# A change to a kernel

A Trainium2 kernel in Tile for eight cores. Each change is traced through the code before it is run; then its result is given, and at the end why.

## The inputs

From the reference program:

~~~python
D_MODEL = 1024
BATCH = 1
SEQ = 1024
DEPTH = 1
CHUNK = 64
N_META = 16
Q_BLOCK = 128
EPS = 1e-6
NEG_INF = -1e30
ROPE_BASE = 10000.0
FOX_HEADS = 8
FOX_HEAD_DIM = D_MODEL // (2 * FOX_HEADS)
FOX_WIDTH = FOX_HEADS * FOX_HEAD_DIM
MLA_HEADS = 8
MLA_NOPE_DIM = 64
MLA_ROPE_DIM = 32
MLA_V_DIM = D_MODEL // (2 * MLA_HEADS)
MLA_Q_RANK = D_MODEL // 4
MLA_KV_RANK = D_MODEL // 8
MLA_QK_DIM = MLA_NOPE_DIM + MLA_ROPE_DIM
MLA_WIDTH = MLA_HEADS * MLA_V_DIM
D_MIX = FOX_WIDTH + MLA_WIDTH
IN_SPLITS = (FOX_WIDTH, FOX_WIDTH, FOX_WIDTH, FOX_HEADS, FOX_WIDTH,
             MLA_Q_RANK, MLA_KV_RANK, MLA_ROPE_DIM, MLA_WIDTH)
D_IN = sum(IN_SPLITS)
kernel_name = "hybrid_fox_mla_parallel_heads"
_drawn_inputs = setup_float32
def setup_float32(seed: int = 0) -> dict:
    key = jax.random.key(0)
    ks = jax.random.split(key, 14)
    n = jax.random.normal
    f32 = jnp.float32
    return {
        "x": n(ks[0], (BATCH, SEQ, D_MODEL), f32),
        "meta": n(ks[1], (N_META, D_MODEL), f32),
        "norm_pre": 1.0 + 0.05 * n(ks[2], (DEPTH, D_MODEL), f32),
        "norm_post": 1.0 + 0.05 * n(ks[3], (DEPTH, D_MODEL), f32),
        "w_in": n(ks[4], (DEPTH, D_MODEL, D_IN), f32) * D_MODEL ** -0.5,
        "b_f": 2.0 + 0.5 * n(ks[5], (DEPTH, FOX_HEADS), f32),
        "q_norm": 1.0 + 0.05 * n(ks[6], (DEPTH, MLA_Q_RANK), f32),
        "w_uq": n(ks[7], (DEPTH, MLA_Q_RANK, MLA_HEADS * MLA_QK_DIM), f32) * MLA_Q_RANK ** -0.5,
        "kv_norm": 1.0 + 0.05 * n(ks[8], (DEPTH, MLA_KV_RANK), f32),
        "w_ukv": n(ks[9], (DEPTH, MLA_KV_RANK, MLA_HEADS * (MLA_NOPE_DIM + MLA_V_DIM)), f32) * MLA_KV_RANK ** -0.5,
        "w_out": n(ks[10], (DEPTH, D_MIX, D_MODEL), f32) * D_MIX ** -0.5,
    }
def setup_float32(seed=0):
    import zlib
    import numpy as np
    out = dict(_drawn_inputs(seed))
    spreads = {}
    factors = {'q_norm': 5.054, 'kv_norm': 3.14}
    for name, (base, spread) in spreads.items():
        noise = np.random.default_rng([zlib.crc32(name.encode()), seed]).standard_normal(out[name].shape)
        drawn = base * np.exp(spread * noise) if base else spread * noise
        out[name] = __import__('jax').numpy.asarray(drawn.astype(out[name].dtype))
    for name, factor in factors.items():
        out[name] = (out[name] * factor).astype(out[name].dtype)
    return out
def setup_inputs():
    return {k: jnp.asarray(v).astype(jnp.bfloat16) for k, v in setup_float32(0).items()}
~~~

## The kernel

This version passes the check below. Lines that stand in the diff are not repeated here, as marked.

~~~python
import numpy as np
import ml_dtypes
from concourse import mybir
import concourse.bass as bass
from concourse.masks import make_identity
BF = mybir.dt.bfloat16
F32 = mybir.dt.float32
A = mybir.AluOpType
AF = mybir.ActivationFunctionType
X = mybir.AxisListType.X
PSUM = bass.MemoryType.PSUM
NEG = -1e30
EPS = 1e-6
def input_shard_spec():
    return {}
def _consts():
    p = np.arange(128)
    bf = ml_dtypes.bfloat16
    triS = np.where(p[None, :] > p[:, None], NEG, 0.0)
    triT = triS.T
    mlaS = np.where((p[None, :] >= 64) & (p[:, None] < 64), NEG, 0.0)
    mlaT = mlaS.T
    upper = (p[:, None] <= p[None, :])
    group = ((p[:, None] % 32) == (p[None, :] % 32))
    metacol = (p < 16)[:, None]
    cb = np.concatenate([triS, triT, mlaS, mlaT, upper, group, metacol], axis=1).astype(bf)
    pos = np.concatenate([np.arange(1024) + 16, np.minimum(p, 15)]).astype(np.float32)
    inv = np.float32(10000.0) ** (-np.arange(0, 32, 2, dtype=np.float32) / np.float32(32))
    ang = pos[:, None] * inv[None, :].astype(np.float32)
    rope = np.concatenate([np.cos(ang), np.sin(ang)], axis=1).astype(np.float32)
    return cb, rope
def kernel(tc, ins, outs):
    nc = tc.nc
    cb_np, rope_np = _consts()
    ALL = [list(range(8))]
    x = ins["x"][0]
    w_in = ins["w_in"][0].rearrange("(k p) c -> p k c", p=128)
# ... lines 38 to 44 stand in the diff
        xTm = pool.tile([128, 8, 128], BF, name="xTm")
        g8 = pool.tile([8, 128], BF, name="g8")
        nc.sync.dma_start(out=g8[:], in_=ins["norm_pre"][0].rearrange("(k p) -> k p", p=128))
# ... lines 48 to 72 stand in the diff
        wlat = pool.tile([128, 8, 416], BF, name="wlat")
        nc.sync.dma_start(out=wlat[:], in_=w_in[:, :, 2056:2472])
        cb_d = nc.inline_tensor(cb_np)
        cb = pool.tile([128, 769], BF, name="cb")
        nc.sync.dma_start(out=cb[:], in_=cb_d[:, :])
        triS, triT, mlaS, mlaT = (cb[:, 128 * n:128 * n + 128] for n in range(4))
        bfb = pool.tile([128, 1], BF, name="bfb")
        nc.sync.dma_start(out=bfb[:], in_=ins["b_f"][0:1, bass.ds(pid, 1)].partition_broadcast(128))
        norms = pool.tile([128, 3], BF, name="norms")
        nc.sync.dma_start(out=norms[:, 0:2], in_=ins["q_norm"][0].rearrange("(k p) -> p k", p=128))
        nc.sync.dma_start(out=norms[:, 2:3], in_=ins["kv_norm"][0].rearrange("(k p) -> p k", p=128))
        rope_d = nc.inline_tensor(rope_np)
        rope_own = pool.tile([128, 32], F32, name="rope_own")
        nc.sync.dma_start(out=rope_own[:], in_=rope_d[bass.ds(pid * 128, 128), :])
        rope_meta = pool.tile([128, 32], F32, name="rope_meta")
        nc.sync.dma_start(out=rope_meta[:], in_=rope_d[1024:1152, :])
        wukv = pool.tile([128, 1024], BF, name="wukv")
        nc.sync.dma_start(out=wukv[:], in_=ins["w_ukv"][0])
        wuq = pool.tile([128, 2, 768], BF, name="wuq")
        nc.sync.dma_start(out=wuq[:], in_=ins["w_uq"][0].rearrange("(k p) c -> p k c", p=128))
        wukv_own = pool.tile([128, 128], BF, name="wukv_own")
        nc.sync.dma_start(out=wukv_own[:], in_=ins["w_ukv"][0][:, bass.ds(pid * 128, 128)])
        wout = pool.tile([128, 8, 1024], BF, name="wout")
        gpost = pool.tile([128, 256], BF, name="gpost")
        xres = pool.tile([128, 4, 256], BF, name="xres")
        def late_loads():
            for n in range(2):
                nc.sync.dma_start(out=wout[64 * n:64 * n + 64, :, :],
                                  in_=ins["w_out"][0][512 * n:512 * n + 512, :].rearrange("(r p) c -> p r c", p=64))
            xv = x.rearrange("(q t) d -> t q d", q=4)
            for g in range(4):
                nc.sync.dma_start(out=gpost[32 * g:32 * g + 32, :],
                                  in_=ins["norm_post"][0, 256 * g:256 * g + 256].partition_broadcast(32))
                nc.sync.dma_start(out=xres[32 * g:32 * g + 32, :, :],
                                  in_=xv[bass.ds(pid * 32, 32), :, 256 * g:256 * g + 256])
        eps = pool.tile([128, 1], F32, name="eps")
        nc.vector.memset(eps[:], EPS)
        onec = pool.tile([128, 1], BF, name="onec")
        nc.vector.memset(onec[:], 1.0)
        one32 = pool.tile([128, 1], F32, name="one32")
# ... lines 113 to 119 stand in the diff
        pay = pool.tile([128, 8, 322], BF, name="pay")
# ... lines 121 to 128 stand in the diff
        ones32 = pool.tile([128, 128], F32, name="ones32")
        nc.gpsimd.memset(ones32[:], 1.0)
        ones32 = ones32[:]
        mcol = {}
        for h in ("fox", "mla"):
            mcol[h] = pool.tile([128, 8, 3], F32, name=f"mcol_{h}")
            nc.gpsimd.memset(mcol[h][:], -3e38)
        kn = pool.tile([128, 8, 97], BF, name="kn")
        nc.gpsimd.memset(kn[:, :, 96:97], 1.0)
        nc.gpsimd.memset(pay[:].bitcast(F32), 0.0)
        nc.gpsimd.memset(pay[:, :, 320:321], 1.0)
        upper_t = pool.tile([128, 257], F32, name="upper_t")
        nc.gpsimd.tensor_copy(upper_t[:], cb[:, 512:769])
        upper, group, mcolmask = upper_t[:, 0:128], upper_t[:, 128:256], upper_t[:, 256:257]
        knm = pool.tile([128, 97], BF, name="knm")
        Vm = pool.tile([128, 65], BF, name="Vm")
        kTm = pool.tile([128, 128], BF, name="kTm")
        for dst in (V[:, 8, 64:65], knm[:, 96:97], Vm[:, 64:65]):
            nc.gpsimd.tensor_copy(dst, mcolmask)
        norm32 = pool.tile([128, 3], F32, name="norm32")
        nc.gpsimd.tensor_copy(norm32[:], norms[:])
        bf32 = pool.tile([128, 1], F32, name="bf32")
        nc.gpsimd.tensor_copy(bf32[:], bfb[:])
        def col(ap, n):
            return ap.rearrange("p (k o) -> p k o", o=1).broadcast_to([128, ap.shape[1], n])
        wn = pool.tile([128, 8, 193], BF, name="wn")
# ... lines 155 to 162 stand in the diff
        z = pool.tile([128, 9], F32, name="z")
        gates = pool.tile([128, 8, 128], F32, name="gates")
        gE = pool.tile([128, 8, 128], F32, name="gE")
        gs = pool.tile([128, 8, 128], BF, name="gs")
        rbs = pool.tile([128, 1152], F32, name="rbs")
        def blk(t):
            return xTm[:] if t == 8 else xT[:, :, 128 * t:128 * t + 128]
        def rstd(dst, src, n):
# ... lines 171 to 192 stand in the diff
            rstd(rr, ss[:, 0:n], 1024)
# ... lines 194 to 213 stand in the diff
        def silu(t0, n):
            gh = gE[:, t0:t0 + n, :]
            nc.gpsimd.tensor_scalar(gh, gates[:, t0:t0 + n, :], -1.0, 80.0, A.mult, A.min)
            nc.scalar.activation(gh, gh, AF.Exp)
# ... lines 218 to 231 stand in the diff
        nc.vector.scalar_tensor_tensor(nz[:], z[:], -1.0, z[:], A.mult, A.min)
        nc.scalar.activation(nz[:], nz[:], AF.Exp)
        nc.scalar.activation(nz[:], nz[:], AF.Ln, bias=one32[:])
        nc.vector.scalar_tensor_tensor(lf[:], z[:], 0.0, nz[:], A.min, A.subtract)
        nc.vector.tensor_tensor(lf[:, 0:1], lf[:, 0:1], mcolmask, A.mult)
# ... lines 237 to 257 stand in the diff
                nn = 128 * len(tiles)
                if c == 0:
                    nc.scalar.copy(kT[64:67, 512 * c:512 * c + nn], cr[0:3, 0:nn])
                else:
                    nc.vector.tensor_copy(kT[64:67, 512 * c:512 * c + nn], cr[0:3, 0:nn])
        ownG = pool.tile([128, 8, 128], BF, name="ownG")
        nc.vector.tensor_tensor(ownG[:], xT[:, :, bass.ds(dpid * 128, 128)], col(gpre[:], 128), A.mult)
        rown = pool.tile([128, 1], F32, name="rown")
# ... lines 266 to 272 stand in the diff
        def rope(dst, src, tab, nh, scl, eng=None):
            eng = eng or nc.vector
            c = tab[:, 0:16].rearrange("p (o f) -> p o f", o=1).broadcast_to([128, nh, 16])
            s = tab[:, 16:32].rearrange("p (o f) -> p o f", o=1).broadcast_to([128, nh, 16])
            tmp = rot.tile([128, nh, 64], F32, name="rp", tag=f"rp{nh}", bufs=2)
            for o, (xs, t) in enumerate((((0, 16), c), ((16, 32), s), ((0, 16), s), ((16, 32), c))):
                if scl is None:
                    eng.tensor_tensor(tmp[:, :, 16 * o:16 * o + 16], src[:, :, xs[0]:xs[1]], t, A.mult)
                else:
# ... lines 282 to 359 stand in the diff
            if h == "fox":
                return kT[0:rows, 128 * j:128 * j + 128]
            return kTm[0:rows, :] if j == 8 else e[0:rows, j, 128:256]
        def v_of(h, j):
            if h == "fox":
                return V[:, j, :]
            return Vm[:] if j == 8 else e[:, j, 256:321]
        def kspan(h, j0, j1, rows):
            if h == "fox":
# ... lines 369 to 442 stand in the diff
            nc.vector.tensor_copy(mt[:].rearrange("p s f -> p (s f)"), tp2[:, 0:256])
            em = rot.tile([128, 8, 32], BF, name="em", tag="em", bufs=2)
            with tc.collective(replica_groups=ALL, shared_outs=[em[:]], sems=1) as cc:
                (s0,) = cc.sems
                inc = cc.remote_dma_broadcast_einops(em[:], mt[:], remote_sem=s0, rearrange="R P S F -> S P R F")
# ... lines 448 to 454 stand in the diff
                                     start=(rr_ == 0), stop=(rr_ == 7), tile_position=(0, 32 * g))
# ... lines 456 to 462 stand in the diff
            t1 = rot.tile([128, 256], F32, name="t1", tag="t1", bufs=2)
            nc.vector.scalar_tensor_tensor(t1[:], yp[:, 0:256], r1[:, 0:1], gpost[:], A.mult, A.mult)
            yo = rot.tile([128, 256], BF, name="yo", tag="yo", bufs=2)
            nc.vector.tensor_tensor(yo[:], t1[:], xres[:, p, :], A.add)
            yg = rot.tile([128, 8, 256], BF, name="yg", tag="yg", bufs=2)
            with tc.collective(replica_groups=ALL, shared_outs=[yg[:]], sems=1) as cc:
                (s0,) = cc.sems
                inc = cc.remote_dma_broadcast_einops(yg[:], yo[:], remote_sem=s0, repeat="R p f -> S p R f")
                cc.wait_inc(s0, inc, acquire=[yg[:]])
# ... lines 472 to 516 stand in the diff
~~~

## The check

Each version is built for the chip and then run in the instruction-level simulator with its race detector on. The run must end, and the outputs must be finite and agree with the reference within bounds. A version can fail by a data race, a semaphore race, a deadlock, NaN or inf, wrong values, a read of memory that it has not written, or a refusal by the build. The simulator fills memory that was never written with NaN and refuses most reads of bytes that still belong to an earlier tile. Tile gives a tile its slot at its first write; tiles of one tag take their slots in the order in which the code first writes them, while other ready work may be reordered; a deadlock over slots is found when the kernel is built. The race detector takes semaphore waits and drains, with what follows from them, as order. Queue order serves between TensorE's matmuls and transposes, except in the row-tile case below; on another engine it does not order a compute instruction's write after an earlier compute instruction's read, whatever the distance. It also counts as data races, when nothing orders them, two engines on one PSUM bank and 32-partition quadrant, reads included; two matmuls from different row tiles of one tiling mode into one bank and quadrant; and two Pool instructions in which different Q7 cores both read or both write the same 16 partitions, the cores being counted from each operand's start partition. A wait on an engine's compute instruction covers its earlier compute instructions. Most reads of SBUF or PSUM bytes last written under another tensor's name are refused, padding included.

## Change 1, to the kernel above

~~~diff
--- before.py
+++ after.py
@@ -38,7 +38,8 @@
     nc.scalar.preload_act_table_set("natural_log_exp_and_others")
     with tc.tile_pool(name="sb", bufs=1) as pool, \
             tc.tile_pool(name="rot", bufs=3) as rot, \
-            tc.tile_pool(name="pp", bufs=1, space=PSUM) as pp:
+            tc.tile_pool(name="pp", bufs=1, space=PSUM) as pp, \
+            tc.manual_schedule():
         def bank(tag, bufs, dt=F32, n=512):
             return pp.tile([128, n], dt, name=tag, tag=tag, bufs=bufs)
         xT = pool.tile([128, 8, 1024], BF, name="xT")
@@ -48,25 +49,27 @@
         def load_x(t0, t1):
             nc.sync.dma_start_transpose(out=xT[:, :, 128 * t0:128 * t1], in_=x[128 * t0:128 * t1, :])
         load_x(0, 1)
-        apid = nc.scalar.partition_id()
-        dpid = nc.vector.partition_id()
-        wqk_raw = pool.tile([128, 8, 128], BF, name="wqk_raw")
-        wn_raw = pool.tile([128, 8, 193], BF, name="wn_raw")
-        def load_w(dst, off, n=64):
-            nc.scalar.dma_start(out=dst, in_=w_in[:, :, bass.ds(apid * n + off, n)])
-        load_w(wqk_raw[:, :, 0:64], 0)
-        load_w(wqk_raw[:, :, 64:128], 512)
-        load_w(wn_raw[:, :, 0:64], 1024)
-        load_w(wn_raw[:, :, 64:128], 1544)
-        load_w(wn_raw[:, :, 128:192], 2472)
-        load_w(wn_raw[:, :, 192:193], 1536, 1)
         ident_t = pool.tile([128, 128], BF, name="ident")
         make_identity(nc, ident_t[:])
         ident = ident_t[:]
-        for t in range(1, 4):
-            load_x(t, t + 1)
+        apid = nc.scalar.partition_id()
+        dpid = nc.vector.partition_id()
+        gpid = nc.gpsimd.partition_id()
+        wqk_raw = pool.tile([128, 8, 128], BF, name="wqk_raw")
+        wn_raw = pool.tile([128, 8, 193], BF, name="wn_raw")
+        def load_w(eng, i, dst, off, n=64):
+            eng.dma_start(out=dst, in_=w_in[:, :, bass.ds(i * n + off, n)])
+        load_w(nc.scalar, apid, wqk_raw[:, :, 0:64], 0)
+        load_w(nc.scalar, apid, wqk_raw[:, :, 64:128], 512)
+        load_w(nc.scalar, apid, wn_raw[:, :, 0:64], 1024)
+        load_x(1, 2)
+        load_x(2, 3)
+        load_w(nc.gpsimd, gpid, wn_raw[:, :, 192:193], 1536, 1)
+        load_w(nc.gpsimd, gpid, wn_raw[:, :, 64:128], 1544)
+        load_w(nc.gpsimd, gpid, wn_raw[:, :, 128:192], 2472)
         nc.vector.memset(xTm[:].bitcast(F32), 0.0)
         nc.sync.dma_start_transpose(out=xTm[:, :, 0:16], in_=ins["meta"][:, :])
+        load_x(3, 4)
         load_x(4, 6)
         load_x(6, 8)
         pid = nc.sync.partition_id()
@@ -113,7 +116,7 @@
         nc.vector.memset(one32[:], 1.0)
         ones9 = pool.tile([128, 9], F32, name="ones9")
         nc.vector.memset(ones9[:], 1.0)
-        gps0 = pp.tile([128, 8], BF, name="gps0", tag="C", bufs=2)
+        gps0 = pp.tile([128, 8], BF, name="gps0", tag="C", bufs=1)
         nc.tensor.transpose(gps0[:], g8[:], ident_t[0:8, 0:8])
         gpre = pool.tile([128, 8], BF, name="gpre")
         nc.vector.tensor_copy(gpre[:], gps0[:])
@@ -121,8 +124,8 @@
         qT = pool.tile([128, 1024], BF, name="qT")
         kT = pool.tile([128, 1152], BF, name="kT")
         nc.gpsimd.memset(qT[64:128, :].bitcast(F32), 0.0)
+        nc.gpsimd.memset(kT[64:128, :].bitcast(F32), 0.0)
         nc.gpsimd.memset(qT[64:67, :], 1.0)
-        nc.gpsimd.memset(kT[64:128, :].bitcast(F32), 0.0)
         nc.gpsimd.memset(kT[96:97, 0:1040], 1.0)
         V = pool.tile([128, 9, 65], BF, name="V")
         nc.gpsimd.memset(V[:, 0:8, 64:65], 1.0)
@@ -155,8 +158,14 @@
         wqk = pool.tile([128, 8, 128], BF, name="wqk")
         nc.vector.scalar_tensor_tensor(wqk[:, :, 0:64], wqk_raw[:, :, 0:64], 0.125, col(gpre[:], 64), A.mult, A.mult)
         nc.vector.tensor_tensor(wqk[:, :, 64:128], wqk_raw[:, :, 64:128], col(gpre[:], 64), A.mult)
-        for c0, c1 in ((0, 64), (64, 128), (128, 193)):
+        def fold_wn(c0, c1):
             nc.vector.tensor_tensor(wn[:, :, c0:c1], wn_raw[:, :, c0:c1], col(gpre[:], c1 - c0), A.mult)
+        junkw = pool.tile([128, 512], BF, name="junkw")
+        nc.vector.memset(junkw[:].bitcast(F32), 0.0)
+        def warm(n, w=512):
+            ps = bank("O", 1)
+            for _ in range(n):
+                nc.tensor.matmul(ps[:, 0:w], lhsT=junkw[:, 0:128], rhs=junkw[:, 0:w], start=True, stop=True)
         r = pool.tile([128, 9], F32, name="r")
         rh = pool.tile([128, 9], BF, name="rh")
         rl = pool.tile([128, 9], BF, name="rl")
@@ -171,22 +180,16 @@
             nc.scalar.activation(dst, src, AF.Ln, bias=eps[:], scale=1.0 / n)
             nc.scalar.activation(dst, dst, AF.Exp, scale=-0.5)
         def project(t0, n):
-            qk = bank("A", 3)
-            nat = bank("B", 3)
-            ss = bank("C", 2)
+            qk = bank("A", 4)
+            ss = bank("C", 1)
             for u in range(n):
                 src = blk(t0 + u)
                 sq = rot.tile([128, 8, 128], BF, name="sq", tag="sq", bufs=4)
-                if (t0 + u) % 3 == 2:
-                    nc.vector.tensor_tensor(sq[:], src, src, A.mult)
-                else:
-                    nc.scalar.activation(sq[:], src, AF.Square)
+                nc.scalar.activation(sq[:], src, AF.Square)
                 for k in range(8):
                     nc.tensor.matmul(qk[:, 128 * u:128 * u + 128], lhsT=wqk[:, k, :], rhs=src[:, k, :],
                                      start=(k == 0), stop=(k == 7))
-                for k in range(8):
-                    nc.tensor.matmul(nat[:, 193 * u:193 * u + 193], lhsT=src[:, k, :], rhs=wn[:, k, :],
-                                     start=(k == 0), stop=(k == 7))
+                yield
                 for k in range(8):
                     nc.tensor.matmul(ss[:, u:u + 1], lhsT=sq[:, k, :], rhs=onec[:], start=(k == 0), stop=(k == 7))
             rr = r[:, t0:t0 + n]
@@ -194,20 +197,27 @@
             nc.vector.tensor_copy(rh[:, t0:t0 + n], rr)
             nc.vector.tensor_tensor(rl[:, t0:t0 + n], rr, rh[:, t0:t0 + n], A.subtract)
             yield
-            rb = bank("C", 2)
+            nat = bank("B", 2)
+            for u in range(n):
+                src = blk(t0 + u)
+                for k in range(8):
+                    nc.tensor.matmul(nat[:, 193 * u:193 * u + 193], lhsT=src[:, k, :], rhs=wn[:, k, :],
+                                     start=(k == 0), stop=(k == 7))
+            rb = bank("C", 1)
             for u in range(n):
                 j = t0 + u
                 o = rb[:, 128 * u:128 * u + 128]
                 nc.tensor.matmul(o, lhsT=rh[:, j:j + 1].to_broadcast([128, 128]), rhs=ident, start=True, stop=False)
                 nc.tensor.matmul(o, lhsT=rl[:, j:j + 1].to_broadcast([128, 128]), rhs=ident, start=False, stop=True)
             c0, w = 128 * t0, 128 * n
-            nc.scalar.copy(rbs[:, c0:c0 + w], rb[:, 0:w])
             src = nat[:, 0:193 * n].rearrange("p (b c) -> p b c", b=n)
-            nc.vector.tensor_tensor(V[:, t0:t0 + n, 0:64], src[:, :, 0:64], col(rr, 64), A.mult)
             zz = z[:, 0:1] if t0 == 8 else z[:, 1 + t0:1 + t0 + n]
             nc.vector.tensor_tensor(zz, src[:, :, 192], rr, A.mult)
+            nc.vector.tensor_tensor(V[:, t0:t0 + n, 0:64], src[:, :, 0:64], col(rr, 64), A.mult)
             if t0 < 8:
                 nc.vector.tensor_tensor(gates[:, t0:t0 + n, :], src[:, :, 64:192], col(rr, 128), A.mult)
+            nc.scalar.copy(rbs[:, c0:c0 + w], rb[:, 0:w])
+            if t0 < 8:
                 nc.vector.tensor_tensor(qT[0:64, c0:c0 + w], qk[0:64, 0:w], rbs[0:64, c0:c0 + w], A.mult)
             nc.vector.tensor_tensor(kT[0:64, c0:c0 + w], qk[64:128, 0:w], rbs[64:128, c0:c0 + w], A.mult)
             yield
@@ -218,14 +228,32 @@
             nc.scalar.activation(gh, gh, AF.Ln, bias=one32[:])
             nc.scalar.activation(gh, gh, AF.Exp, scale=-1.0)
             nc.gpsimd.tensor_tensor(gs[:, t0:t0 + n, :], gates[:, t0:t0 + n, :], gh, A.mult)
-        prev = None
-        for t0, n in ((0, 2), (2, 2), (4, 2), (6, 2), (8, 1)):
-            cur = project(t0, n)
-            next(cur)
-            if prev is not None:
-                next(prev)
-            prev = cur
-        next(prev)
+        warm(10)
+        pr = [project(t0, n) for t0, n in ((0, 2), (2, 2), (8, 1), (4, 2), (6, 2))]
+        next(pr[0])
+        warm(3)
+        next(pr[0])
+        next(pr[0])
+        warm(2)
+        next(pr[1])
+        fold_wn(0, 64)
+        fold_wn(64, 193)
+        warm(2)
+        next(pr[0])
+        next(pr[1])
+        next(pr[2])
+        next(pr[1])
+        next(pr[2])
+        next(pr[1])
+        next(pr[3])
+        next(pr[3])
+        next(pr[2])
+        next(pr[3])
+        next(pr[4])
+        next(pr[4])
+        next(pr[3])
+        next(pr[4])
+        next(pr[4])
         nz = pool.tile([128, 9], F32, name="nz")
         lf = pool.tile([128, 9], F32, name="lf")
         nc.vector.tensor_scalar(z[:], z[:], bf32[:, 0:1], None, A.add)
@@ -237,21 +265,22 @@
         pre = pool.tile([128, 9], F32, name="pre")
         nc.vector.memset(pre[:, 0:1], 0.0)
         nc.vector.tensor_tensor_scan(pre[:, 1:9], ones9[:, 0:8], lf[:, 0:8], 0.0, A.mult, A.add)
-        cps = bank("C", 2)
-        nc.tensor.matmul(cps[:, 0:9], lhsT=upper, rhs=lf[:], start=True, stop=False)
-        nc.tensor.matmul(cps[:, 0:9], lhsT=ones32, rhs=pre[:], start=False, stop=True)
         ncum = pool.tile([128, 9], F32, name="ncum")
-        nc.vector.tensor_scalar(ncum[:], cps[:, 0:9], -1.0, None, A.mult)
-        nc.vector.tensor_tensor(ncum[:, 0:1], ncum[:, 0:1], mcolmask, A.mult)
         n3 = pool.tile([128, 9, 3], BF, name="n3")
-        for s in range(3):
-            nc.vector.tensor_copy(n3[:, :, s], ncum[:])
-            if s < 2:
-                nc.vector.tensor_tensor(ncum[:], ncum[:], n3[:, :, s], A.subtract)
+        def cum_mm():
+          cps = bank("C", 1)
+          nc.tensor.matmul(cps[:, 0:9], lhsT=upper, rhs=lf[:], start=True, stop=False)
+          nc.tensor.matmul(cps[:, 0:9], lhsT=ones32, rhs=pre[:], start=False, stop=True)
+          nc.vector.tensor_scalar(ncum[:], cps[:, 0:9], -1.0, None, A.mult)
+          nc.vector.tensor_tensor(ncum[:, 0:1], ncum[:, 0:1], mcolmask, A.mult)
+          for s in range(3):
+              nc.vector.tensor_copy(n3[:, :, s], ncum[:])
+              if s < 2:
+                  nc.vector.tensor_tensor(ncum[:], ncum[:], n3[:, :, s], A.subtract)
         def cum_rows():
             for c in range(3):
                 tiles = range(4 * c, min(9, 4 * c + 4))
-                cr = bank("C", 2)
+                cr = bank("C", 1)
                 for u, j in enumerate(tiles):
                     src = 0 if j == 8 else j + 1
                     nc.tensor.matmul(cr[0:3, 128 * u:128 * u + 128], lhsT=n3[:, src, :], rhs=ident, start=True, stop=True)
@@ -266,7 +295,6 @@
         nc.vector.tensor_copy(rown[:], r[:, bass.ds(dpid, 1)])
         metaG = pool.tile([128, 8, 128], BF, name="metaG")
         nc.gpsimd.tensor_tensor(metaG[:], xTm[:], col(gpre[:], 128), A.mult)
-        cum_rows()
         qn = pool.tile([128, 8, 96], BF, name="qn")
         rp = pool.tile([128, 8, 64], F32, name="rp")
         e = pool.tile([128, 8, 322], BF, name="e")
@@ -282,78 +310,79 @@
                     eng.scalar_tensor_tensor(tmp[:, :, 16 * o:16 * o + 16], src[:, :, xs[0]:xs[1]], scl, t, A.mult, A.mult)
             eng.tensor_tensor(dst[:, :, 0:16], tmp[:, :, 0:16], tmp[:, :, 16:32], A.subtract)
             eng.tensor_tensor(dst[:, :, 16:32], tmp[:, :, 32:48], tmp[:, :, 48:64], A.add)
-        def mla_pre():
-            lat = bank("A", 3)
+        latb = {}
+        ro, rm = rown[:], r[:, 8:9]
+        cl = pool.tile([128, 416], BF, name="cl")
+        clm = pool.tile([128, 160], BF, name="clm")
+        junk = pool.tile([128, 256], F32, name="junk")
+        s2 = pool.tile([128, 3], F32, name="s2")
+        rs2 = pool.tile([128, 3], F32, name="rs2")
+        cT = pool.tile([128, 512], BF, name="cT")
+        kr1 = pool.tile([128, 1, 32], BF, name="kr1")
+        def mla_lat():
+            lat = bank("A", 4)
             for k in range(8):
                 nc.tensor.matmul(lat[:, 0:416], lhsT=ownG[:, k, :], rhs=wlat[:, k, :], start=(k == 0), stop=(k == 7))
-            latm = bank("A", 3)
+            latm = bank("A", 4)
             for k in range(8):
                 nc.tensor.matmul(latm[:, 0:160], lhsT=metaG[:, k, :], rhs=wlat[:, k, 256:416], start=(k == 0), stop=(k == 7))
-            ro, rm = rown[:], r[:, 8:9]
-            cl = pool.tile([128, 416], BF, name="cl")
-            clm = pool.tile([128, 160], BF, name="clm")
             nc.vector.tensor_scalar(cl[:], lat[:, 0:416], ro, None, A.mult)
             nc.vector.tensor_scalar(clm[:], latm[:, 0:160], rm, None, A.mult)
-            junk = pool.tile([128, 256], F32, name="junk")
-            s2 = pool.tile([128, 3], F32, name="s2")
             nc.scalar.activation(junk[:], lat[:, 0:256], AF.Square, scale=ro, accum_out=s2[:, 0:1])
             nc.scalar.activation(junk[:, 0:128], lat[:, 256:384], AF.Square, scale=ro, accum_out=s2[:, 1:2])
             nc.scalar.activation(junk[:, 0:128], latm[:, 0:128], AF.Square, scale=rm, accum_out=s2[:, 2:3])
-            rs2 = pool.tile([128, 3], F32, name="rs2")
             rstd(rs2[:, 0:1], s2[:, 0:1], 256)
             rstd(rs2[:, 1:3], s2[:, 1:3], 128)
-            yield
-            tp = bank("B", 3, BF, 1024)
+        def mla_tp():
+            tp = bank("B", 2, BF, 1024)
             for n in range(3):
                 nc.tensor.transpose(tp[:, 128 * n:128 * n + 128], cl[:, 128 * n:128 * n + 128], ident)
             nc.tensor.transpose(tp[:, 384:512], clm[:, 0:128], ident)
-            cT = pool.tile([128, 512], BF, name="cT")
             nc.vector.tensor_scalar(cT[:, 0:128], tp[:, 0:128], norm32[:, 0:1], None, A.mult)
             nc.vector.tensor_scalar(cT[:, 128:256], tp[:, 128:256], norm32[:, 1:2], None, A.mult)
             nc.vector.tensor_scalar(cT[:, 256:512], tp[:, 256:512], norm32[:, 2:3], None, A.mult)
-            kr1 = pool.tile([128, 1, 32], BF, name="kr1")
             rope(kr1[:], cl[:, 384:416].rearrange("p (o f) -> p o f", o=1), rope_own[:], 1, None, nc.gpsimd)
             nc.gpsimd.tensor_copy(kn[:, :, 64:96], kr1[:].broadcast_to([128, 8, 32]))
             rope(knm[:, 64:96].rearrange("p (o f) -> p o f", o=1), clm[:, 128:160].rearrange("p (o f) -> p o f", o=1),
                  rope_meta[:], 1, None, nc.gpsimd)
-            yield
-            kvm = bank("C", 2)
+        def mla_q(n):
+            qp = bank("A", 4)
+            for k in range(2):
+                nc.tensor.matmul(qp[:, 0:384], lhsT=cT[:, 128 * k:128 * k + 128], rhs=wuq[:, k, 384 * n:384 * n + 384],
+                                 start=(k == 0), stop=(k == 1))
+            v = qp[:, 0:384].rearrange("p (h c) -> p h c", h=4)
+            nc.scalar.activation(qn[:, 4 * n:4 * n + 4, 0:64], v[:, :, 0:64], AF.Copy, scale=rs2[:, 0:1])
+            rope(qn[:, 4 * n:4 * n + 4, 64:96], v[:, :, 64:96], rope_own[:], 4, rs2[:, 0:1])
+        def mla_kv(n):
+            kvp = bank("A", 4)
+            nc.tensor.matmul(kvp[:], lhsT=cT[:, 256:384], rhs=wukv[:, 512 * n:512 * n + 512], start=True, stop=True)
+            v = kvp[:].rearrange("p (h c) -> p h c", h=4)
+            nc.vector.tensor_scalar(kn[:, 4 * n:4 * n + 4, 0:64], v[:, :, 0:64], rs2[:, 1:2], None, A.mult)
+            nc.scalar.activation(pay[:, 4 * n:4 * n + 4, 256:320], v[:, :, 64:128], AF.Copy, scale=rs2[:, 1:2])
+        def mla_kvm():
+            kvm = bank("C", 1)
             nc.tensor.matmul(kvm[:, 0:128], lhsT=cT[:, 384:512], rhs=wukv_own[:], start=True, stop=True)
-            for n in range(2):
-                kvp = bank("A", 3)
-                nc.tensor.matmul(kvp[:], lhsT=cT[:, 256:384], rhs=wukv[:, 512 * n:512 * n + 512], start=True, stop=True)
-                v = kvp[:].rearrange("p (h c) -> p h c", h=4)
-                nc.vector.tensor_scalar(kn[:, 4 * n:4 * n + 4, 0:64], v[:, :, 0:64], rs2[:, 1:2], None, A.mult)
-                nc.scalar.activation(pay[:, 4 * n:4 * n + 4, 256:320], v[:, :, 64:128], AF.Copy, scale=rs2[:, 1:2])
             nc.scalar.activation(knm[:, 0:64], kvm[:, 0:64], AF.Copy, scale=rs2[:, 2:3])
             nc.scalar.activation(Vm[:, 0:64], kvm[:, 64:128], AF.Copy, scale=rs2[:, 2:3])
-            yield
-            for n in range(2):
-                qp = bank("A", 3)
-                for k in range(2):
-                    nc.tensor.matmul(qp[:, 0:384], lhsT=cT[:, 128 * k:128 * k + 128], rhs=wuq[:, k, 384 * n:384 * n + 384],
-                                     start=(k == 0), stop=(k == 1))
-                v = qp[:, 0:384].rearrange("p (h c) -> p h c", h=4)
-                nc.scalar.activation(qn[:, 4 * n:4 * n + 4, 0:64], v[:, :, 0:64], AF.Copy, scale=rs2[:, 0:1])
-                rope(qn[:, 4 * n:4 * n + 4, 64:96], v[:, :, 64:96], rope_own[:], 4, rs2[:, 0:1])
-            yield
-            tk = bank("B", 3, BF, 1024)
+        def mla_tk():
+            tk = bank("B", 2, BF, 1024)
             for hh in range(8):
                 nc.tensor.transpose(tk[0:97, 128 * hh:128 * hh + 128], kn[:, hh, :], ident)
             nc.scalar.copy(pay[0:97, :, 128:256], tk[0:97, :].rearrange("p (h c) -> p h c", h=8))
-            tm = bank("B", 3, BF, 1024)
+        def mla_tm():
+            tm = bank("C", 1, BF, 1024)
             nc.tensor.transpose(tm[0:97, 0:128], knm[:], ident)
-            nc.vector.tensor_copy(kTm[0:97, :], tm[0:97, 0:128])
-            yield
-            tq = bank("B", 3, BF, 1024)
+            nc.scalar.copy(kTm[0:97, :], tm[0:97, 0:128])
+        def mla_tq():
+            tq = bank("B", 2, BF, 1024)
             for hh in range(8):
                 nc.tensor.transpose(tq[0:96, 128 * hh:128 * hh + 128], qn[:, hh, :], ident)
             nc.vector.tensor_copy(pay[0:96, :, 0:128], tq[0:96, :].rearrange("p (h c) -> p h c", h=8))
+        def mla_send():
             with tc.collective(replica_groups=ALL, shared_outs=[e[:]], sems=1) as cc:
                 (s0,) = cc.sems
                 inc = cc.remote_dma_broadcast_einops(e[:], pay[:], remote_sem=s0, rearrange="R P S F -> S P R F")
                 cc.wait_inc(s0, inc, acquire=[e[:]])
-            yield
         def q_of(h, i, rows):
             return qT[0:rows, 128 * i:128 * i + 128] if h == "fox" else e[0:rows, i, 0:128]
         def k_of(h, j, rows):
@@ -369,74 +398,78 @@
                 return kT[0:rows, 128 * j0:128 * j1].rearrange("p (j c) -> p j c", c=128)
             return e[0:rows, j0:j1, 128:256]
         def max_meta(h):
-            rows = 67 if h == "fox" else 96
-            ps = bank("C", 2)
+            ps = bank("B", 2)
             for i in range(8):
-                nc.tensor.matmul(ps[:, 16 * i:16 * i + 16], lhsT=q_of(h, i, rows), rhs=k_of(h, 8, rows)[:, 0:16],
+                nc.tensor.matmul(ps[:, 16 * i:16 * i + 16], lhsT=q_of(h, i, 128), rhs=k_of(h, 8, 128)[:, 0:16],
                                  start=True, stop=True)
             nc.vector.tensor_reduce(mcol[h][:, :, 2], ps[:, 0:128].rearrange("p (i c) -> p i c", i=8), axis=X, op=A.max)
         def max_block(h, i):
-            rows = 67 if h == "fox" else 96
             for c in range(i // 4 + 1):
                 j0, j1 = 4 * c, min(i + 1, 4 * c + 4)
                 n = 128 * (j1 - j0)
-                ps = bank("B", 3)
+                ps = bank("B", 2)
                 last = j1 == i + 1
-                nc.tensor.matmul(ps[:, 0:n], lhsT=q_of(h, i, rows), rhs=kspan(h, j0, j1, rows), start=True, stop=not last)
+                nc.tensor.matmul(ps[:, 0:n], lhsT=q_of(h, i, 128), rhs=kspan(h, j0, j1, 128), start=True, stop=not last)
                 if last:
                     nc.tensor.matmul(ps[:, n - 128:n], lhsT=ident, rhs=triS if h == "fox" else mlaS, start=False, stop=True)
                 nc.vector.tensor_reduce(mcol[h][:, i, c:c + 1], ps[:, 0:n], axis=X, op=A.max)
+            if i % 4 == 3:
+                half = i // 4
+                m1 = rot.tile([128, 4], F32, name="m1", tag="m1")
+                nc.vector.tensor_reduce(m1[:], mcol[h][:, 4 * half:4 * half + 4, :], axis=X, op=A.max)
+                mb = rot.tile([128, 4], BF, name="mb", tag="mb")
+                nc.vector.tensor_scalar(mb[:], m1[:], -1.0, None, A.mult)
+                mbs[h, half] = mb
+        mbs = {}
         def max_rows(h, half):
-            m1 = rot.tile([128, 4], F32, name="m1", tag="m1")
-            nc.vector.tensor_reduce(m1[:], mcol[h][:, 4 * half:4 * half + 4, :], axis=X, op=A.max)
-            mb = rot.tile([128, 4], BF, name="mb", tag="mb")
-            nc.vector.tensor_scalar(mb[:], m1[:], -1.0, None, A.mult)
-            ps = bank("C", 2)
+            mb = mbs[h, half]
+            ps = bank("C", 1)
             for u in range(4):
                 nc.tensor.matmul(ps[:, 128 * u:128 * u + 128], lhsT=mb[:, u:u + 1].to_broadcast([128, 128]), rhs=ident,
                                  start=True, stop=True)
             if h == "fox":
-                nc.vector.tensor_copy(qT[96:97, 512 * half:512 * half + 512], ps[96:97, :])
+                nc.scalar.copy(qT[96:97, 512 * half:512 * half + 512], ps[96:97, :])
             else:
-                nc.vector.tensor_copy(e[96:97, 4 * half:4 * half + 4, 0:128], ps[96:97, :].rearrange("p (j c) -> p j c", c=128))
+                nc.scalar.copy(e[96:97, 4 * half:4 * half + 4, 0:128], ps[96:97, :].rearrange("p (j c) -> p j c", c=128))
         mix = pool.tile([128, 8, 128], BF, name="mix")
-        def soft(h, i):
-            tiles = [8] + list(range(i + 1))
-            groups = [tiles[n:n + 4] for n in range(0, len(tiles), 4)]
-            pend = []
-            O = bank("C", 2)
-            def pv(item):
-                P, grp = item
-                for u, j in enumerate(grp):
-                    nc.tensor.matmul(O[:, 0:65], lhsT=P[:, 128 * u:128 * u + 128], rhs=v_of(h, j),
-                                     start=(j == 8), stop=(j == i))
-            for grp in groups:
-                ps = bank("A", 3)
-                for u, j in enumerate(grp):
-                    o = ps[:, 128 * u:128 * u + 128]
-                    diag = j == i
-                    nc.tensor.matmul(o, lhsT=k_of(h, j, 97), rhs=q_of(h, i, 97), start=True, stop=not diag)
-                    if diag:
-                        nc.tensor.matmul(o, lhsT=ident, rhs=triT if h == "fox" else mlaT, start=False, stop=True)
-                P = rot.tile([128, 512], BF, name="P", tag="P", bufs=4)
-                n = 128 * len(grp)
-                nc.scalar.activation(P[:, 0:n], ps[:, 0:n], AF.Exp, scale=1.0 if h == "fox" else 96.0 ** -0.5)
-                pend.append((P, grp))
-                if len(pend) > 1:
-                    yield
-                    pv(pend.pop(0))
-            yield
-            pv(pend.pop(0))
+        Obank = {}
+        Oall = pp.tile([128, 7, 65], F32, name='Oall', tag='O', bufs=1)
+        pend = []
+        def finish_block(h, i):
+            O = Obank.pop((h, i))
             rc = rot.tile([128, 1], F32, name="rc", tag="rc")
             nc.vector.reciprocal(rc[:], O[:, 64:65])
             o0 = 0 if h == "fox" else 64
             nc.vector.scalar_tensor_tensor(mix[:, i, o0:o0 + 64], O[:, 0:64], rc[:, 0:1], gs[:, i, o0:o0 + 64], A.mult, A.mult)
-        def run(g):
-            for _ in g:
-                pass
+        def flush():
+            P, grp = pend.pop(0)
+            for u, (h, i, j) in enumerate(grp):
+                if j == 8:
+                    Obank[h, i] = Oall[:, (i + (8 if h == "mla" else 0)) % 7, :]
+                nc.tensor.matmul(Obank[h, i], lhsT=P[:, 128 * u:128 * u + 128], rhs=v_of(h, j),
+                                 start=(j == 8), stop=(j == i))
+                if j == i:
+                    finish_block(h, i)
+        def soft_group(grp):
+            ps = bank("A", 4)
+            for u, (h, i, j) in enumerate(grp):
+                o = ps[:, 128 * u:128 * u + 128]
+                diag = j == i
+                nc.tensor.matmul(o, lhsT=k_of(h, j, 128), rhs=q_of(h, i, 128), start=True, stop=not diag)
+                if diag:
+                    nc.tensor.matmul(o, lhsT=ident, rhs=triT if h == "fox" else mlaT, start=False, stop=True)
+            P = rot.tile([128, 512], BF, name="P", tag="P", bufs=4)
+            n = 128 * len(grp)
+            nc.scalar.activation(P[:, 0:n], ps[:, 0:n], AF.Exp, scale=1.0 if grp[0][0] == "fox" else 96.0 ** -0.5)
+            pend.append((P, grp))
+            if len(pend) > 2:
+                flush()
+        def groups(h, i0, i1):
+            tiles = [(h, i, j) for i in range(i0, i1) for j in [8] + list(range(i + 1))]
+            return [tiles[n:n + 4] for n in range(0, len(tiles), 4)]
         yw = outs[0][0]
         def piece(p):
-            tp2 = bank("B", 3, BF, 1024)
+            tp2 = bank("B", 2, BF, 1024)
             for u in range(2):
                 nc.tensor.transpose(tp2[:, 128 * u:128 * u + 128], mix[:, 2 * p + u, :], ident)
             mt = rot.tile([128, 8, 32], BF, name="mt", tag="mt", bufs=2)
@@ -448,7 +481,7 @@
                 cc.wait_inc(s0, inc, acquire=[em[:]])
             return em
         def outproj(p, em):
-            yp = bank("A", 3)
+            yp = bank("A", 4)
             for rr_ in range(8):
                 for g in range(4):
                     nc.tensor.matmul(yp[32 * g:32 * g + 32, 0:256], lhsT=em[:, rr_, :], rhs=wout[:, rr_, 256 * g:256 * g + 256],
@@ -456,7 +489,7 @@
             js = rot.tile([128, 256], F32, name="js", tag="js", bufs=2)
             s1 = rot.tile([128, 1], F32, name="s1", tag="s1", bufs=2)
             nc.scalar.activation(js[:], yp[:, 0:256], AF.Square, accum_out=s1[:])
-            gps = bank("C", 2)
+            gps = bank("C", 1)
             nc.tensor.matmul(gps[:, 0:1], lhsT=group, rhs=s1[:], start=True, stop=True)
             r1 = rot.tile([128, 1], F32, name="r1", tag="r1", bufs=2)
             rstd(r1[:], gps[:, 0:1], 1024)
@@ -472,45 +505,64 @@
             for g in range(4):
                 dst = yw[256 * p:256 * p + 256, 256 * g:256 * g + 256].rearrange("(r t) f -> t r f", r=8)
                 nc.sync.dma_start(out=dst, in_=yg[32 * g:32 * g + 32, :, :])
-        pre_steps = mla_pre()
+        mla_lat()
+        cum_mm()
+        mla_tp()
+        cum_rows()
+        mla_q(0)
+        mla_q(1)
+        max_meta("fox")
+        max_block("fox", 0)
+        max_block("fox", 1)
+        mla_kvm()
+        mla_kv(0)
+        mla_kv(1)
+        max_block("fox", 2)
+        mla_tq()
+        max_block("fox", 3)
+        mla_tk()
+        mla_tm()
+        max_block("fox", 4)
+        mla_send()
+        late_loads()
+        max_rows("fox", 0)
         silu(0, 4)
-        max_meta("fox")
-        for i in range(4):
+        fg = groups("fox", 0, 4)
+        for n, i in enumerate((5, 6, 7)):
+            soft_group(fg[n])
             max_block("fox", i)
-            if i == 1:
-                next(pre_steps)
-        max_rows("fox", 0)
-        next(pre_steps)
         silu(4, 4)
-        for i in range(4):
-            max_block("fox", 4 + i)
-            run(soft("fox", i))
-            next(pre_steps)
-        late_loads()
+        for g in fg[3:]:
+            soft_group(g)
         max_rows("fox", 1)
-        for i in range(4):
-            run(soft("fox", 4 + i))
-            if i == 3:
+        fg = groups("fox", 4, 8)
+        for n, g in enumerate(fg):
+            soft_group(g)
+            if n == 3:
                 max_meta("mla")
-                max_block("mla", 0)
-                max_block("mla", 1)
-        max_block("mla", 2)
-        max_block("mla", 3)
+            if n > 3 and n - 4 < 4:
+                max_block("mla", n - 4)
         max_rows("mla", 0)
+        mg = groups("mla", 0, 4)
+        for n, g in enumerate(mg):
+            soft_group(g)
+            if n < 4:
+                max_block("mla", 4 + n)
+        max_rows("mla", 1)
         ems = {}
-        for i in range(4):
-            max_block("mla", 4 + i)
-            run(soft("mla", i))
-            if i % 2:
-                ems[i // 2] = piece(i // 2)
-            if i == 3:
+        mg = groups("mla", 4, 8)
+        for n, g in enumerate(mg):
+            soft_group(g)
+            if n == 2:
+                ems[0] = piece(0)
+                ems[1] = piece(1)
+            if n == 4:
                 outproj(0, ems[0])
-        max_rows("mla", 1)
-        for i in range(4, 8):
-            run(soft("mla", i))
-            if i == 5:
-                ems[2] = piece(2)
+            if n == 6:
                 outproj(1, ems[1])
+        while pend:
+            flush()
+        ems[2] = piece(2)
         ems[3] = piece(3)
         outproj(2, ems[2])
         outproj(3, ems[3])
~~~

### Trace

1. Hunks in order.
 - Pools: `tc.manual_schedule()` is added.
 - Loads: `wn_raw` columns 64:193 move to the GpSimd queue, and the `load_x` order changes.
 - `gps0`: tag C goes from `bufs=2` to 1.
 - Memsets: the zeroing of `kT` rows 64:128 moves ahead of `qT[64:67]`.
 - `fold_wn`, `junkw`, `warm` are new, with PSUM tag O at 1 buffer.
 - `project`: tags A 4, B 2, C 1; a new yield inside the `u` loop; `nat` moves after the statistics.
 - Driver: hand-written `next` calls.
 - `cum_mm` becomes a function; `mla_pre` is split into functions.
 - `max_*`: the row count becomes 128; `mb` is made early.
 - `soft` becomes `soft_group`/`flush` with `Oall` [128,7,65].
 - The tail order is new.

2. PSUM space. A 4 + B 2 + C 1 + O 1 = 8 banks of 2 KiB, the whole 16 KiB. `Oall` is 7·65·4 = 1820 bytes, inside one bank. The warm tiles share tag O; they are never read, so each is released after its matmuls. `warm` does not run after `Oall` starts. The space fits.

3. Loads. `wn_raw` is written 0:64 by ACT's queue and 64:128, 128:192, 192:193 by GpSimd's: disjoint, all 193 covered. `gpid` belongs to the GpSimd engine that uses it. All transposing DMAs stay on `nc.sync`, so only one crossbar stream exists. `fold_wn(0, 64)` and `fold_wn(64, 193)` cover `wn` before the first `nat` matmul, which is the fourth `next(pr[0])`.

4. Does the moved `kT` memset spoil a later row? Zeros go to rows 64:128, then ones to row 96 columns 0:1040, then `cum_rows` writes 64:67. `qT` rows 64:128 are zeroed before `qT[64:67]` gets ones. All 128 rows of both are therefore written once the projection fills rows 0:64. The 128-row fox matmuls add only 0·0 terms and row 96, and `qT` row 96 is 0 for a block until its `max_rows`, which comes after that block's maximum.

5. Tag C with one slot. Yields for n=2: after qk of u=0; after ss of u=0 and qk of u=1; after `rstd`; at the end. For n=1 there are three. First trips: `pr[0]` finishes ss at its third `next`, and its `rb` comes before `pr[1]`'s ss. Middle: `pr[2]`'s ss is complete and read before `pr[1]`'s `rb`. Later: the second `next(pr[3])` writes ss column 0, then the third `next(pr[2])` writes `rb` in C, while ss column 1 and its `rstd` read come with the following `next(pr[3])`. So `rb` needs a slot that is freed only by work later in the code. The same pattern returns with `pr[4]` and `pr[3]`.

6. Is that a certain deadlock? If the manual schedule pins code order on TensorE, `rb` blocks the ss matmul that would free its slot, and the build would find it. If ready work may pass, the ss matmul of u=1 depends only on `sq` and frees C. What `tc.manual_schedule()` pins is not in the printed lines. This stays a possible D.

7. The other tags. At most three `qk` tiles of A are live, against 4 slots. `nat` in B is consumed within its own step. `mb` has three rotating slots; the fox halves are used before the mla ones exceed them. The score tiles in A are read by Exp at once. P has 4 buffers and `pend` holds at most three.

8. `Oall` accumulation. `start=(j == 8)` clears the written bits of the whole bank over the written quadrants, as the Trainium skill's PSUM page states. Does this damage a neighbouring block? Tiles are listed block by block, and `flush` finishes block i before block i+1 starts, so only one group is open. The data of closed columns stays. VectorE reads of that bank against TensorE writes are in one tensor, whose same-bank pairs Tile serializes. No loss of sums there.

9. 128-row operands for mla. `q_of("mla", i, 128)` is `e[0:128, i, 0:128]`; `pay` was fully zeroed before its partial fills and broadcast into `e`, so all 128 rows hold finite data. `kspan` is likewise from `e`. For j = 8, `k_of` gives `kTm[0:rows, :]`, now `kTm[0:128, :]`. Who writes `kTm`? It is created by `kTm = pool.tile([128, 128], BF, name="kTm")`; the loop below it fills only `V`, `knm` and `Vm`. The only writer is `nc.scalar.copy(kTm[0:97, :], tm[0:97, 0:128])`. Partitions 97 to 127 have no writer. The old code used 96 or 97 rows, so it never touched them.

10. First reader. `max_meta("mla")` runs inside the second fox group loop at n == 3: rhs is `k_of("mla", 8, 128)[:, 0:16]`, 31 partitions never written. All 8 matmuls read them. `e` rows 97:127 are zero, but 0 times a NaN is NaN, so the contents matter too. `soft_group` for mla reads all of `kTm` as lhsT again. Everything between lines 129 and 154 is printed, so no hidden memset of `kTm` exists there, and the remaining regions are in the diff.

11. The tail. `piece(0)` and `piece(1)` at n == 2 of the last groups need `mix` blocks 0 to 3, whose finishing flushes come two groups late. Blocks 4 to 7 are the ones still pending, and block 3's last group is flushed when the second group of this list is appended. It is finished by n == 2.

12. Weighing. The read of `kTm` partitions 97 to 127 happens on every schedule that runs. The tag C ordering could stop the build earlier, but only if code order is pinned strictly. The forecast is a read of never-written memory, first in `max_meta("mla")`, with deadlock the main alternative.

Verdict before the run: it reads memory that it has not written, or goes out of bounds (chance of passing: 4 in 100).

### Result

The version deadlocked.

~~~text
concourse.bass_interp.DeadlockException: Deadlock detected!
Tile C_446 (needed by I-447, InstMatmult from kernel.py::210) is waiting for a slot of tag 'C' (without tag= or offset=, a tile's tag is its name) of pool 'pp' (bufs=1); all of that tag's slots are held by C_408.
If the tiles on a line above must be live at the same time, raise bufs= for their tag or give some of them another tag.
Core 0, ins I-448, InstMatmult from kernel.py::211 deadlocked waiting for instruction I-447, InstMatmult from kernel.py::210 to start in instruction I-448
Core 0, ins I-451, InstTensorCopy from kernel.py::219 deadlocked waiting for instruction I-448, InstMatmult from kernel.py::211 to complete in instruction I-451
Core 0, ins I-452, InstTensorTensor from kernel.py::222 deadlocked waiting for instruction I-451, InstTensorCopy from kernel.py::219 to complete in instruction I-452
Core 0, ins I-453, InstMatmult from kernel.py::194 deadlocked waiting for instruction I-448, InstMatmult from kernel.py::211 to start in instruction I-453
Core 0, ins I-454, InstMatmult from kernel.py::194 deadlocked waiting for instruction I-453, InstMatmult from kernel.py::194 to start in instruction I-454
Core 0, ins I-455, InstMatmult from kernel.py::194 deadlocked waiting for instruction I-454, InstMatmult from kernel.py::194 to start in instruction I-455
Core 0, ins I-459, InstMatmult from kernel.py::194 deadlocked waiting for instruction I-458, InstMatmult from concourse/k
~~~

## Trying a fix

Step 5 already found this. C_446 is the `rb` of `pr[2]`, first written by I-447 at line 210; C_408 is the `ss` of `pr[3]`. I-453 at line 194 begins its column 1, queued behind I-448. Both crossed pairs of `next` calls are swapped, the one for `pr[4]` included.

~~~diff
--- before.py
+++ after.py
@@ -247,10 +247,10 @@
         next(pr[1])
         next(pr[3])
-        next(pr[3])
         next(pr[2])
         next(pr[3])
-        next(pr[4])
+        next(pr[3])
         next(pr[4])
         next(pr[3])
+        next(pr[4])
         next(pr[4])
         next(pr[4])
~~~

Each `rb` is now written and read before the next `ss` takes the single C slot, and each `ss` is read by `rstd` before another C tile. Every generator keeps its number of calls, A holds at most two `qk` tiles, and PSUM stays at eight banks. The fault of step 10 remains: `kTm` partitions 97 to 127 have no writer, yet `max_meta("mla")` reads 128 rows. That refusal is expected next. Chance of passing: 3 in 100.

The patched version read memory that it had not written, or went out of bounds.

~~~text
concourse.bass_interp.WorkerFailure: Worker process crashed during simulation: 2 (exit code 1), 3 (exit code 1), 4 (exit code 1), 6 (exit code 1), 7 (exit code 1), 8 (exit code 1)
Worker 2 raised RuntimeError: Attempt to read data for sbuf tensor kTm_198 (id: 40) accessed memory that's partially uninitialized
(The other workers' errors are in this exception's `raised`, and on stderr.)
~~~

### A second try, on top of the first

The run shows that the first fault is gone and that the one it hid now stands, as step 10 predicted. The message names `kTm_198`, an SBUF tensor partially uninitialized when read. The only writer of `kTm` is `nc.scalar.copy(kTm[0:97, :], tm[0:97, 0:128])`, so 128 - 97 = 31 partitions are never written. The change raised the row counts of 96 and 97 to 128: `max_meta("mla")` reads `k_of("mla", 8, 128)[:, 0:16]`, and `soft_group` later reads all of `kTm`. A repair that keeps the 128-row reads has to give partitions 97 to 127 finite values; zero adds nothing, since those rows of `e` come from the zeroed `pay`. One Pool memset of the whole tile at its creation starts at partition 0 and keeps the 128-row reads. The other operands, `qT`, `kT` and `e`, have all rows written.

~~~diff
--- before.py
+++ after.py
@@ -147,4 +147,5 @@
         Vm = pool.tile([128, 65], BF, name="Vm")
         kTm = pool.tile([128, 128], BF, name="kTm")
+        nc.gpsimd.memset(kTm[:].bitcast(F32), 0.0)
         for dst in (V[:, 8, 64:65], knm[:, 96:97], Vm[:, 64:65]):
             nc.gpsimd.tensor_copy(dst, mcolmask)
~~~

Every partition of `kTm` is written before any matmul reads it, and the later copy of rows 0:97 overlaps the memset, so Tile orders the two. The 128 bfloat16 columns view evenly as 64 fp32 ones, and no space is added. The extra products are zero times zero. What remains is a third fault in the tail, where `Oall` is shared by seven blocks and the collectives are reordered; recounting the slots and flushes there finds none. Chance of passing: 83 in 100.

The patched version passed the check.

The run confirms that the swapped `next` calls and the `kTm` memset together pass; the patched version was not run on a chip. The patch cures both faults. It gives up part of the interleaving: the second `qk` blocks of `pr[3]` and `pr[4]` no longer stand ahead of the preceding `nat` and `rb`. The last forecast's "`Oall` is shared by seven blocks" is false: sixteen blocks take turns in seven slots.

## Why change 1 failed

In a one-slot tag, a tile's last read must not depend on work queued behind the next tile's first write. That tiles take slots in written order is the checker's rule; that TensorE held the later `ss` matmul behind `rb` comes from the message. Before the change no yield stood inside the `u` loop, so one `next` wrote and read the whole `ss`, and tag C had two slots.

The second rule is that a matmul operand's full row range needs a writer. The old 96-row and 97-row reads kept `kTm` within the rows its copy filled.

On a chip. The build stops while the instructions are being ordered, so no program exists and nothing reaches a chip.

The trace in hindsight. Step 5 found the cause with the right steps, and step 12 ranked it below the other fault. Step 6 left open whether "ready work may pass" and so kept the deadlock as only possible. The change puts `tc.manual_schedule()` beside a driver of single `next` calls and `warm` bursts, which points to the written order being held. With that order on TensorE the build stops before any read can happen, so a build failure outranks step 10's read.

Steps 9 and 10 held. With only the `next` calls swapped, the run refused a read of `kTm` as partially uninitialized; with the memset added as well, the patched version passed. The forecast failure was real, and it stood second.

To carry over. When a change cuts a tag to one slot and interleaves generators under a manual schedule, list that tag's tiles from first write to last read in the order of the `next` calls; an overlap in which the earlier tile still needs work queued behind the later tile's first write stops the build, ahead of faults that only a run would meet.
